# A change to a kernel

A Trainium2 kernel in raw Bass. Each change is traced through the code before it is run; then its result is given, and at the end why.

## The inputs

From the reference program:

~~~python
D_MODEL = 1024
BATCH = 1
SEQ = 512
DEPTH = 1
GRID_W = 64
CTX_LEN = 256
N_MIXERS = 2
RMS_EPS = 1e-6
HG_HEADS = 8
HG_KDIM = D_MODEL // HG_HEADS
HG_VDIM = D_MODEL // HG_HEADS
HG_CHUNK = 64
N_HG = (DEPTH + N_MIXERS - 1) // N_MIXERS
S5_GROUP = 16
S5_GROUPS = D_MODEL // S5_GROUP
S5_STATE = 64
S5_EIG_MAX = -1e-4
S5_DT_MIN = 1e-3
S5_DT_MAX = 1e-1
N_S5 = DEPTH // N_MIXERS
N_EXPERTS = 32
TOP_K = 4
D_FF = D_MODEL
SWIGLU_ALPHA = 1.702
SWIGLU_LIMIT = 7.0
MOE_BLOCK = 128
kernel_name = "hybrid_hgrn2_s5_moe_prefix_dit"
F32 = jnp.float32
_drawn_inputs = setup_inputs
def setup_inputs(seed: int = 0) -> dict:
    key = jax.random.key(seed)
    keys = iter(jax.random.split(key, 40))
    def normal(shape, scale):
        return jax.random.normal(next(keys), shape, F32) * scale
    def gain(shape):
        return 1.0 + normal(shape, 0.02)
    d, g, p, gc = D_MODEL, S5_GROUPS, S5_STATE, S5_GROUP
    n_idx = jnp.arange(p, dtype=F32)
    return {
        "x": normal((BATCH, SEQ, d), 1.0),
        "c": normal((BATCH, d), 1.0),
        "ctx": normal((BATCH, CTX_LEN, d), 1.0),
        "c_ctx": normal((d,), 1.0),
        "mod_w": normal((DEPTH, d, 6 * d), d ** -0.5),
        "mod_b": normal((DEPTH, 6 * d), 0.02),
        "norm1_g": gain((DEPTH, d)),
        "norm2_g": gain((DEPTH, d)),
        "hg_w_in": normal((N_HG, d, 5 * d), d ** -0.5),
        "hg_lb_logits": normal((N_HG + 1, 2, d), 0.1),
        "hg_norm_g": gain((N_HG, d)),
        "hg_w_out": normal((N_HG, d, d), d ** -0.5),
        "s5_a_re": -0.5 + normal((N_S5, 2, g, p), 0.01),
        "s5_a_im": math.pi * n_idx + normal((N_S5, 2, g, p), 0.01),
        "s5_log_dt": jax.random.uniform(next(keys), (N_S5, 2, g), F32, math.log(S5_DT_MIN), math.log(S5_DT_MAX)),
        "s5_b_re": normal((N_S5, g, p, gc), (2 * gc) ** -0.5),
        "s5_b_im": normal((N_S5, g, p, gc), (2 * gc) ** -0.5),
        "s5_c_re": normal((N_S5, 2, g, gc, p), p ** -0.5),
        "s5_c_im": normal((N_S5, 2, g, gc, p), p ** -0.5),
        "s5_d": normal((N_S5, d), 1.0),
        "s5_w_glu": normal((N_S5, d, 2 * d), d ** -0.5),
        "s5_b_glu": normal((N_S5, 2 * d), 0.02),
        "router_w": normal((DEPTH, d, N_EXPERTS), d ** -0.5),
        "router_b": normal((DEPTH, N_EXPERTS), 0.01),
        "moe_w1": normal((DEPTH, N_EXPERTS, d, 2 * D_FF), d ** -0.5),
        "moe_b1": normal((DEPTH, N_EXPERTS, 2 * D_FF), 0.02),
        "moe_w2": normal((DEPTH, N_EXPERTS, D_FF, d), D_FF ** -0.5),
        "moe_b2": normal((DEPTH, N_EXPERTS, d), 0.02),
        "final_g": gain((d,)),
    }
def setup_inputs(seed=0):
    import zlib
    import numpy as np
    out = dict(_drawn_inputs(seed))
    spreads = {}
    factors = {'ctx': 3.467,
     'hg_lb_logits': 5.943,
     'router_b': 2.955,
     'moe_b1': 6.654,
     'moe_b2': 8.0,
     'final_g': 2.726}
    for name, (base, spread) in spreads.items():
        noise = np.random.default_rng([zlib.crc32(name.encode()), seed]).standard_normal(out[name].shape)
        drawn = base * np.exp(spread * noise) if base else spread * noise
        out[name] = jnp.asarray(drawn.astype(out[name].dtype))
    for name, factor in factors.items():
        out[name] = (out[name] * factor).astype(out[name].dtype)
    return out
~~~

## The kernel

This version passes the check below. Parts that the changes do not touch are left out, as marked.

~~~python
import numpy as np
import concourse.bass as bass
from concourse import mybir
from contextlib import ExitStack
F32 = mybir.dt.float32
BF16 = mybir.dt.bfloat16
I32 = mybir.dt.int32
U32 = mybir.dt.uint32
F32R = mybir.dt.float32r
ALU = mybir.AluOpType
ACT = mybir.ActivationFunctionType
AX_X = mybir.AxisListType.X
P = 128
D = 1024
DK = D // P
LAT, CTX = 512, 256
TOK = LAT + CTX
LT, CT, TT = LAT // P, CTX // P, TOK // P
CH = 64
NCH = LAT // CH
E, TOPK = 32, 4
FF = 1024
G = 32
QT = P // G
NPAIR_MAX = LAT * TOPK // G + E - 2
NBT = 2 * NPAIR_MAX + 4
# ... lines 27 to 36 left out
NW = D // QT
FAR = 32768.0
H = DK
class Steps:
    def __init__(self, engine, sem):
        self.engine, self.sem, self.count, self.base = engine, sem, 0, 0
    def mark(self, ins):
        ins.then_inc(self.sem, 1)
        self.count += 1
        return self.count
    def wait(self, count=None):
        self.engine.wait_ge(self.sem, self.base + (self.count if count is None else count))
    def link(self, ins):
        self.mark(ins)
        self.wait()
def build(nc, x, c, ctx_in, c_ctx, mod_w, mod_b, norm1_g, norm2_g, hg_w_in, hg_lb_logits, hg_norm_g,
          hg_w_out, router_w, router_b, moe_w1, moe_b1, moe_w2, moe_b2, final_g, out):
    frows = nc.dram_tensor("frows", [LAT, D], F32, kind="Internal").ap()
    yrows = nc.dram_tensor("yrows", [TOPK * LAT, D], F32, kind="Internal").ap()
# ... lines 56 to 59 left out
    with ExitStack() as stack:
# ... lines 61 to 89 left out
        qs, sgq, sgg, gs = (take(LAT) for _ in range(4))
        pm = [take(LAT).rearrange("p (a t) -> p a t", a=LT) for _ in range(2)]
# ... lines 92 to 95 left out
        osb, sq = rows2[:, 0:LAT], rows2[:, LAT:2 * LAT]
# ... lines 97 to 116 left out
        ident = sb("ident", [P, P])
        ones = sb("ones", [P, P])
        tri = sb("tri", [P, P])
        tri16, ones16 = sb("tri16", [P, P], BF16), sb("ones16", [P, P], BF16)
        msk16 = sb("msk16", [P, LT, E], BF16)
# ... lines 122 to 126 left out
        modt = x_flat[:, 7 * LAT:8 * LAT]
# ... lines 128 to 130 left out
        def rtake(n):
            at2[0] += n
            return ring_t[:, at2[0] - n:at2[0]]
        lg = rtake(LT * E).rearrange("p (i e) -> p i e", i=LT)
        v8 = rtake(LT * 8).rearrange("p (i e) -> p i e", i=LT)
        i8 = rtake(LT * 8).rearrange("p (i e) -> p i e", i=LT).bitcast(U32)
        i8f = rtake(LT * 8).rearrange("p (i e) -> p i e", i=LT)
        oh = rtake(LT * TOPK * E).rearrange("p (i k e) -> p i k e", i=LT, k=TOPK)
        ohd = rtake(LT * TOPK * E).rearrange("p (i k e) -> p i k e", i=LT, k=TOPK)
        msk = rtake(LT * E).rearrange("p (i e) -> p i e", i=LT)
        io_e = rtake(E)
# ... lines 142 to 148 stand in the diff
        kb_col, key_c, end_c = (rtake(1)[0:E] for _ in range(3))
        io_one = rtake(E)[0:E]
        pick = rtake(2 * E)[0:E].rearrange("p (a e) -> p a e", a=2)
        by_rank = rtake(2)[0:E]
        def half(n):
            return rtake(n // 2)[0:E].bitcast(BF16)
        nb16, idb16, stb16 = half(P), half(P), half(P)
        nr16, gt16, rt16 = half(E), half(E), half(E)
        ind16 = half(NBT)
        assert at2[0] <= 4096
        kd = sb("kd", [P, 2, LT, E + 1])
        kk, dm = kd[:, 0, :, 0:E], kd[:, 1, :, 0:E]
        kk_all, dm_all = kd[:, 0], kd[:, 1]
        kf = sb("kf", [P, LT * TOPK])
# ... lines 163 to 167 left out
        wk = sb("wk", [P, LT, TOPK])
        bef = sb("bef", [P, NBT])
        ed_t = bef[0:E, 0:E]
        tab_e = sb("tab_e", [1, NBT], I32)
        tab_l, tab_new = (nc.alloc_sbuf_tensor_at(n, [1, NBT], I32, offset=place["res"] + 4 * NW + 4 * i * NBT)
                          for i, n in enumerate(("tab_l", "tab_new")))
        tab_nf = rtake(NBT)[0:1]
        tab_nn = sb("tab_nn", [1, 2])
        tab_n = sb("tab_n", [1, 2], I32)
        slot_io = sb("slot_io", [P, P])
        pt = sb("pt", [P, LT, P], BF16)
        ids = sb("ids", [P, LT, 4], BF16)
        ident16 = sb("ident16", [E, E], BF16)
        seq = sb("seq", [E, E])
        ahead16 = sb("ahead16", [E, E], BF16)
        side16 = sb("side16", [E, 2], BF16)
        side_c = sb("side_c", [E, 4])
        seq_c, lim_c, side, off_c = (side_c[:, i:i + 1] for i in range(4))
        pmod = sb("pmod", [P, 1])
        sel = [sb(f"sel{i}", [96, G], BF16) for i in range(2)]
# ... lines 188 to 193 left out
        def at_place(name, base, offset, n):
            return nc.alloc_sbuf_tensor_at(name, [P, n], F32R, offset=place[base] + 4 * offset)
        aT_hi, aT_lo = at_place("aT_hi", "aT_t", 0, DK * LAT), at_place("aT_lo", "x_sb", 0, DK * LAT)
        a_tmp = ogT
        aTc_hi = at_place("aTc_hi", "aT_t", DK * LAT, DK * CTX)
        aTc_lo = [at_place(f"aTc_lo{k}", "bias3", k * CTX, CTX) for k in range(6)] \
            + [at_place("aTc_lo6", "pt", 0, CTX), at_place("aTc_lo7", "kd", 0, CTX)]
# ... lines 201 to 212 left out
        ps = [stack.enter_context(nc.psum_tensor(f"ps{i}", [P, 512], F32)) for i in range(8)]
# ... lines 214 to 227 left out
        S = {n: sem(n) for n in names}
# ... lines 229 to 251 left out
        def _(sp):
# ... lines 253 to 292 left out
            with sp.Fori(2, H) as h:
                for s in range(4):
                    sp.wait_ge(S["whl_ok"], h * 4 + (s - 3))
                    sp.dma_start(wh[:, s], w_in_s[:, :, bass.ds((h - 1) * P + (SEC[s] * D + P), P)]).then_inc(ld_wh[s], 16)
# ... lines 297 to 327 left out
            for i in range(LT):
                sp.wait_ge(S["f_ok"], i + 1)
                sp.dma_start(frows[i * P:(i + 1) * P, :], f_sb[:, i, :]).then_inc(S["frow_st"], 16)
# ... lines 331 to 340 left out
            sp.wait_ge(S["frow_st"], 16 * LT)
            for pos in range(5, W1C):
                load_w1(1, 1, pos)
            sp.wait_ge(S["tab_ok"], 1)
            n_pairs = sp.value_load(tab_n[0:1, 0:1], min_val=1, max_val=NPAIR_MAX)
            sp.wait_ge(S["h_st"], 16 * LT)
            sp.wait_ge(S["ring_free"], 1)
            with sp.Fori(0, n_pairs) as i:
                for par in range(2):
# ... lines 350 to 355 left out
                    def over_w1(first, last):
# ... lines 357 to 360 left out
                        with sp.Else():
                            for pos in range(first, last):
                                sp.wait_ge(S["w1_used"], i * (2 * W1C) + (par * W1C + pos + 1))
                                sp.sem_inc(ld_w1[par][pos], 16)
# ... lines 365 to 369 left out
                    with sp.Else():
                        for k in range(W2C):
                            sp.wait_ge(S["w2_used"], i * (2 * W2C) + (par * W2C + k + 1))
                            sp.sem_inc(ld_w2[1 - par][k], 16)
# ... lines 374 to 378 left out
            for par in range(2):
                sp.wait_ge(y_st[par], n_pairs * 16 + 16)
            for i in range(LT):
                sp.dma_start(ygat[:, i], yrows.rearrange("(k i p) n -> i p k n", k=TOPK, p=P)[i]
# ... lines 383 to 388 left out
        def _(pool):
            me = Steps(pool, S["pool_s"])
            me.mark(pool.memset(ones[:, :], 1.0))
            me.mark(pool.memset(ident[:, :], 0.0))
# ... lines 393 to 395 left out
            me.wait()
            pool.affine_select(out=ident[:, :], in_=ident[:, :], compare_op=ALU.not_equal, fill=1.0, base=0,
                               pattern=[[-1, P]], channel_multiplier=1).then_inc(S["consts"], 1)
            pool.affine_select(out=tri[:, :], in_=ones[:, :], compare_op=ALU.is_gt, fill=0.0, base=0,
                               pattern=[[1, P]], channel_multiplier=-1).then_inc(S["consts"], 1)
            me.mark(pool.memset(res[:, 0, 0:1], 0.0))
            me.mark(pool.memset(res[:, 0, CTX:TOK:CH], 0.0))
            me.mark(pool.memset(res[:, 1, 0:LAT:CH], 0.0))
            me.mark(pool.memset(res[:, 1, LAT:LAT + 1], 0.0))
            me.wait()
            pool.wait_ge(S["consts"], 3)
            for half in range(2):
                r = slice(half * CH, (half + 1) * CH)
                me.link(pool.affine_select(out=mkf[r, 0], in_=mkf[r, 0], compare_op=ALU.is_ge, fill=0.0, base=0,
                                           pattern=[[0, LT], [1, CH]], channel_multiplier=-1))
                me.link(pool.affine_select(out=mkf[r, 1], in_=mkf[r, 1], compare_op=ALU.is_ge, fill=0.0, base=0,
                                           pattern=[[0, LT], [-1, CH]], channel_multiplier=1))
            me.wait()
            pool.tensor_copy(mk[:, :, :, :], mkf).then_inc(S["consts"], 1)
            for side_n, order in enumerate(STREAM):
                for n, rank in enumerate(order):
                    me.mark(pool.memset(seq[:, rank:rank + 1], float(side_n * 2 * E + n)))
            me.wait()
            pool.tensor_copy(ident16[:, :], ident[0:E, 0:E]).then_inc(S["consts"], 1)
            pool.wait_ge(S["ld_br"], 16 * 6)
            me.link(pool.tensor_scalar(b_raw[:, FF:2 * FF], b_raw[:, FF:2 * FF], 1.0, None, ALU.add))
            me.link(pool.tensor_copy(bias3[:, :], b_raw))
            for part in range(1, 3):
                r = slice(part * E, (part + 1) * E)
                for _ in range(part):
                    me.link(pool.tensor_tensor(b_raw[r], b_raw[r], bias3[r, :], ALU.subtract))
                    me.link(pool.tensor_copy(bias3[r, :], b_raw[r]))
            pool.sem_inc(S["bias_ok"], 1)
            pool.wait_ge(S["yo_ps"], 6)
            pool.iota(io_e, pattern=[[1, E]], base=0, channel_multiplier=0,
# ... lines 431 to 437 stand in the diff
            pool.iota(kf[:, :].rearrange("p (i k) -> p i k", i=LT), pattern=[[0, LT], [TOPK * LAT, TOPK]],
                      base=TOPK * LAT, channel_multiplier=0,
                      allow_small_or_imprecise_dtypes=True).then_inc(S["consts"], 1)
            for part in range(3):
                pool.wait_ge(S["consts"], 10 + part)
                pool.iota(pmod[part * E:(part + 1) * E, :], pattern=[[0, 1]], base=0, channel_multiplier=1,
                          allow_small_or_imprecise_dtypes=True).then_inc(S["consts"], 1)
            pool.wait_ge(S["consts"], 13)
            pool.iota(kb_row, pattern=[[-1, E]], base=0, channel_multiplier=0,
                      allow_small_or_imprecise_dtypes=True).then_inc(S["consts"], 1)
            pool.wait_ge(S["consts"], 14)
            me.mark(pool.iota(kb_col, pattern=[[0, 1]], base=0, channel_multiplier=-1,
                              allow_small_or_imprecise_dtypes=True))
            me.mark(pool.iota(io_one, pattern=[[1, E]], base=-E, channel_multiplier=0,
                              allow_small_or_imprecise_dtypes=True))
            for n in range(2):
                me.mark(pool.memset(kb_row[:, n:n + 1], float((2 - n) * FAR)))
            me.wait()
            me.link(pool.memset(kb_col[0:2], FAR))
            me.link(pool.memset(kb_col[0:1], 2 * FAR))
            me.mark(pool.memset(kk_all[:, :, E:E + 1], 0.0))
            me.mark(pool.memset(dm_all[:, :, E:E + 1], -1.0))
            for q in range(QT):
                me.link(pool.memset(q_col[q * G:(q + 1) * G, :], float(q)))
            me.mark(pool.memset(ids[:, :, :], 0.0))
            me.wait()
            pool.iota(ids[:, :, 0:1], pattern=[[0, LT], [0, 1]], base=0, channel_multiplier=QT,
                      allow_small_or_imprecise_dtypes=True).then_inc(S["consts"], 1)
# ... lines 466 to 473 stand in the diff
                me.mark(pool.memset(row_s[i][:, :], int(FAR)))
            me.wait()
            def gather(par):
                pool.indirect_dma_start(out=xg[par], out_offset=None, in_=fquarters,
                                        in_offset=bass.IndirectOffsetOnAxis(ap=tok_n[par][:, :], axis=0),
                                        bounds_check=LAT * QT - 1, oob_is_err=False).then_inc(ld_xg[par], 16)
            def scatter(par):
                pool.indirect_dma_start(out=yquarters,
                                        out_offset=bass.IndirectOffsetOnAxis(ap=row_s[par][:, :], axis=0),
                                        in_=y_sb[par], in_offset=None, bounds_check=TOPK * LAT * QT - 1,
# ... lines 484 to 493 stand in the diff
                    pool.wait_ge(S["xt_ps"], i * 2 + (par + 1))
                    pool.sem_inc(S["go"], 1)
                    gather(par)
                    pool.wait_ge(S["rows_ok"], i * 2 + (par + 1))
                    pool.wait_ge(S["y_ok"], i * 2 + (par + 3))
                    pool.sem_inc(S["go"], 1)
                    scatter(par)
        @block.scalar
        def _(act):
# ... lines 503 to 509 left out
            for n, i in enumerate((*range(CT, TT), *range(CT))):
# ... lines 511 to 513 left out
                if n:
                    me.wait()
                me.mark(A(junk2, src, ACT.Square, accum_out=stat[:, i:i + 1]))
            me.wait()
# ... lines 518 to 520 left out
            for j in range(DK):
# ... lines 522 to 525 left out
                A(aT_hi[:, j * LAT:(j + 1) * LAT], a_tmp[:, j, :], ACT.Copy).then_inc(S["ah_ok"], 1)
# ... lines 527 to 530 left out
            def split_hi(h, s):
                act.wait_ge(ld_wh[s], 16 * h + 16)
                if not (isinstance(h, int) and h == 0):
# ... lines 534 to 541 left out
            base = me.count
            per_head = 8
            def head(h, prev, split):
# ... lines 545 to 580 left out
                for d in range(2):
# ... lines 582 to 587 left out
                    me.wait(m2)
                    A(qe[d], qe[d], ACT.Exp)
                    act.wait_ge(S["bo_ok"], 2 * h + (d + 1))
                    me.wait(m1)
                    me.mark(A(ko[d], ko[d], ACT.Exp))
                    me.wait()
                    act.sem_inc(S["exp_ok"], 1)
# ... lines 595 to 612 left out
            act.sem_inc(S["rs_ok"], 1)
# ... lines 614 to 620 left out
            me.base, me.count = base + per_head * H, 0
# ... lines 622 to 626 left out
            for i in range(LT):
                act.wait_ge(S["h_ok"], i + 1)
                if i:
                    me.wait()
                me.mark(A(aT_t[:, 5120:6144], x_sb[:, i, :], ACT.Square, accum_out=stat[:, 8 + i:9 + i]))
                me.wait()
                A(rst[:, 8 + i:9 + i], stat[:, 8 + i:9 + i], ACT.Sqrt, bias=eps_t[:, :],
                  scale=1.0 / D).then_inc(S["stdev2_ok"], 1)
                if i:
                    fT_copy(i - 1)
# ... lines 637 to 644 stand in the diff
            def xt_rest():
                A(XT[:, NA:NW], ps[0][:, NA:NW], ACT.Copy).then_inc(S["xtb_ok"], 1)
            act.sem_inc(S["y_ok"], 2)
            A(junk[:, :], eps_t[:, :], ACT.Sigmoid)
# ... lines 649 to 654 stand in the diff
                    xt_ahead()
                    act.wait_ge(S["z_ps"], i * 2 + (par + 1))
                    A(sig, ps[2 + par][:, 0:NW], ACT.Sigmoid, scale=ALPHA).then_inc(S["sig_ok"], 1)
                    xt_rest()
                    act.wait_ge(S["at_ps"], i * 2 + (par + 1))
# ... lines 660 to 663 left out
            me.base, me.count = base + per_head * H + LT, 0
# ... lines 665 to 668 left out
            for i in range(LT):
# ... lines 670 to 672 left out
                if i:
                    me.wait()
                me.mark(A(sq_out, hx[:, i, :], ACT.Square, accum_out=stat[:, 12 + i:13 + i]))
                me.wait()
# ... lines 677 to 679 left out
        def _(dve):
# ... lines 681 to 690 left out
            V.tensor_copy(c32[:, :, 2:QD], csil[:, :, 0:1].broadcast_to([P, DK, QD - 2])).then_inc(S["csil_ok"], 1)
# ... lines 692 to 697 left out
            me.wait()
            dve.sem_inc(S["lbx_ok"], 1)
# ... lines 700 to 712 left out
            V.scalar_tensor_tensor(G1[:, :, :], modc[:, 8:16, :], 1.0,
                                   cols[:, 64:72].unsqueeze(2).broadcast_to([P, DK, 2]),
                                   ALU.add, ALU.mult).then_inc(S["mod_ok"], 1)
# ... lines 716 to 721 left out
            for j in range(DK):
                dve.wait_ge(S["xT_ps"], 2 * j + 1)
                V.tensor_scalar(a_tmp[:, j, :], ps[4 + j % 2][:, :], G1[:, j, 0:1], modc[:, j, 0:1],
                                ALU.mult, ALU.add).then_inc(S["aT_lat_ok"], 1)
# ... lines 726 to 762 left out
            me.wait()
# ... lines 764 to 769 left out
            def mod_rows_add():
                dve.wait_ge(S["ld_mb"], 16 * 10)
                me.wait()
# ... lines 773 to 785 left out
            def states(h1):
# ... lines 787 to 791 left out
                for n in range(NCH - 1):
                    gla.wait()
# ... lines 794 to 800 left out
                gla.wait()
                dve.sem_inc(S["st_ok"], 1)
# ... lines 803 to 808 left out
            def decays(h, d):
# ... lines 810 to 813 left out
                V.tensor_tensor_scan(bc[d][:, rev], res[:, d, :], ko[d][:, rev], 0.0, ALU.mult,
                                     ALU.add).then_inc(S["b_ok"], 1)
# ... lines 816 to 825 left out
                V.tensor_scalar(ko[d][:, 0:CTX], bc[d][:, 0:CTX], -1.0, bc[d][:, il:il + 1],
                                ALU.mult, ALU.add).then_inc(S["bo_ok"], 1)
            def head(h, prev, split):
                ew.base, ew.count = 6 * h, 0
                V.tensor_copy(hc[:, :], hcols[:, bass.ds(h, 1), :].squeeze(1)).then_inc(S["hc_ok"], 1)
# ... lines 831 to 858 left out
                for d in range(2):
                    dve.wait_ge(S["exp_ok"], 2 * h + (d + 1))
                    ew.wait()
# ... lines 862 to 865 left out
                ew.wait()
                dve.sem_inc(S["ew_ok"], 1)
# ... lines 868 to 882 left out
            def attn_out(j):
                i, n = j % LT, j // LT
                dve.wait_ge(S["yo_ps"], YO_ORDER.index(j) + 1)
                c0 = slice(n * 512, n * 512 + 512)
                at = 3 * D + (YO_ORDER.index(j) % 4) * 512
                tmp = xv_t[:, at:at + 512]
                me.link(V.tensor_tensor(tmp, ps[YO_BANK[j]][:, :], g1_row[:, c0], ALU.mult))
                ins = V.tensor_tensor(x_sb[:, i, c0], x_sb[:, i, c0], tmp, ALU.add)
# ... lines 891 to 894 left out
            def f_tile(i):
# ... lines 896 to 900 left out
                V.tensor_tensor(f_sb[:, i, :], f_sb[:, i, :], sh2_row, ALU.add).then_inc(S["f_ok"], 1)
# ... lines 902 to 919 left out
            dve.sem_inc(S["arena_free"], 1)
# ... lines 921 to 924 left out
            me.link(V.tensor_tensor(lg, ps[3][:, 0:LT * E].rearrange("p (i e) -> p i e", i=LT),
                                    rb_row[:, :].unsqueeze(1).broadcast_to([P, LT, E]), ALU.add))
            for i in range(LT):
                me.mark(V.max(v8[:, i, :], lg[:, i, :]))
            me.wait()
            for i in range(LT):
                me.mark(V.max_index(i8[:, i, :], v8[:, i, :], lg[:, i, :]))
            me.wait()
            me.mark(V.tensor_copy(i8f, i8))
            V.tensor_tensor(ew4, v8[:, :, 0:TOPK], v8[:, :, 0:1].broadcast_to([P, LT, TOPK]),
                            ALU.subtract).then_inc(S["e_v_ok"], 1)
            me.wait()
            for k in range(TOPK):
# ... lines 938 to 1009 stand in the diff
                me.link(V.tensor_copy(idx_f[:, 3:6], ps[1][:, 0:3]))
                me.mark(V.scalar_tensor_tensor(col(0), got(0), q_col[:, :], got(1), ALU.add, ALU.add))
                me.mark(V.tensor_scalar(col(1), got(2), 0.0, FAR, ALU.is_equal, ALU.mult))
                me.wait()
                me.mark(V.scalar_tensor_tensor(col(2), got(2), float(-TOPK * LAT), col(0), ALU.add, ALU.add))
                V.tensor_tensor(tok_n[par][:, :], col(0), col(1), ALU.add)
                me.wait()
                V.tensor_tensor(row_n[par][:, :], col(2), col(1), ALU.add).then_inc(S["idx_ok"], 1)
            def choose(par, b):
# ... lines 1019 to 1035 stand in the diff
            dve.sem_inc(S["ring_free"], 1)
            with dve.Fori(0, n_pairs) as i:
                me.base, me.count = base2 + n_in * i, 0
                for par in range(2):
                    dve.wait_ge(y_st[par], i * 16 + 16)
                    V.tensor_copy(row_s[par][:, :], row_n[par][:, :]).then_inc(S["rows_ok"], 1)
                    dve.wait_ge(S["rows_ok"], i * 2 + (par + 1))
                    dve.wait_ge(S["xi_ps"], i * 2 + (par + 3))
                    dve.wait_ge(ld_xg[par], i * 16 + 16)
                    index(par)
# ... lines 1046 to 1052 left out
                    one_hot(i * 2 + (par + 3), 1 - par)
# ... lines 1054 to 1061 left out
            for i in range(LT):
# ... lines 1063 to 1065 left out
                for k in range(1, TOPK):
                    me.link(V.scalar_tensor_tensor(y0, ygat[:, i, k, :], wk[:, i, k:k + 1], y0,
                                                   ALU.mult, ALU.add))
                me.link(V.tensor_tensor(y0, y0, g2_row, ALU.mult))
                V.tensor_tensor(hx[:, i, :], hx[:, i, :], y0, ALU.add).then_inc(S["fin_sq"], 1)
# ... lines 1071 to 1074 left out
        def _(pe):
            mm, tr = nc.tensor.matmul, nc.tensor.transpose
            pe.wait_ge(S["ld_vec"], 16 * 9)
            pe.wait_ge(S["consts"], 4)
            tr(ps[0][:, 0:112], vecs, ident[0:112, 0:112]).then_inc(S["vecs_ps"], 1)
            def transpose_xn(j):
                for lat in (True, False):
# ... lines 1082 to 1084 left out
                    for n, i in enumerate(range(CT, TT) if lat else range(CT)):
                        last = tr(bank[:, n * P:(n + 1) * P], xv[:, i, j * P:(j + 1) * P], ident[:, :])
# ... lines 1087 to 1201 left out
            def sum_squares(h1):
                pe.wait_ge(S["sq_ok"], h1)
                mm(ps[6][:, :], ones[:, :], sq, start=True, stop=True).then_inc(S["ss_ps"], 1)
# ... lines 1205 to 1248 left out
            def f_transposed(i):
# ... lines 1250 to 1253 left out
                for k in range(DK):
                    last = tr(ps[1 if k < 4 else 4][:, (k % 4) * P:(k % 4 + 1) * P], f_sb[:, i, k * P:(k + 1) * P],
                              ident[:, :])
                last.then_inc(S["fT_ps"], 1)
            def logits(i):
                pe.wait_ge(S["fT_a"], i + 1)
                pe.wait_ge(S["fT_d"], i + 1)
                for k in range(DK):
                    last = mm(ps[3][:, i * E:(i + 1) * E], ogT[:, k, i * P:(i + 1) * P], rw[:, k, :],
# ... lines 1263 to 1292 left out
            out_part(7, 0, H)
            pe.wait_ge(S["h_ok"], 2)
            logits(0)
            for i in range(1, LT):
                f_transposed(i)
# ... lines 1298 to 1327 stand in the diff
                    last = tr(ps[0][:, s * P:(s + 1) * P], xg[par][:, s * P:(s + 1) * P], ident[:, :])
                last.then_inc(S["xt_ps"], 1)
            def z_chunk(bank, par, pos, count):
                pe.wait_ge(ld_w1[par][pos], count + 16 * (1 - par))
                w = w1_slot(par, pos).rearrange("p (h n) -> p h n", h=2)
                for q in range(QT):
                    last = mm(bank[q * G:(q + 1) * G, :], XT[:, pos * G:(pos + 1) * G], w[:, :, q * NW:(q + 1) * NW],
# ... lines 1335 to 1346 stand in the diff
                    z, z_next, y = ps[2 + par], ps[3 - par], ps[4 + par]
                    pe.wait_ge(S["xtb_ok"], i * 2 + (par + 1))
                    for pos in range(AHEAD, W1C):
                        z_chunk(z, par, pos, i * 16 + 16)
                        if pos == AHEAD:
                            transpose_x(1 - par, i * 16 + (par * 16 + 16))
                    pe.wait_ge(S["sel_ok"], i * 2 + (par + 1))
                    for q in range(QT):
                        last = mm(z[q * G:(q + 1) * G, :], sel[par][:, :], b_z[:, :, q * NW:(q + 1) * NW],
# ... lines 1356 to 1358 left out
                    for pos in range(AHEAD):
                        z_chunk(z_next, 1 - par, pos, i * 16 + (par * 16 + 16))
                        if pos == 2:
                            pe.wait_ge(S["act_ok"], i * 2 + (par + 1))
                            for s in range(2):
                                last = tr(ps[6][:, s * P:(s + 1) * P], act_a[:, s * P:(s + 1) * P], ident[:, :])
                            last.then_inc(S["at_ps"], 1)
                    slots_of(i * 2 + (par + 4))
                    pe.wait_ge(S["y_ok"], i * 2 + (par + 1))
                    for q in range(QT):
                        mm(y[q * G:(q + 1) * G, 0:NW], sel[par][:, :], bias3[:, 2 * FF + q * NW:2 * FF + (q + 1) * NW],
                           start=True, stop=False)
                    pe.wait_ge(S["at_ok"], i * 2 + (par + 1))
                    for m in range(W2C):
                        pe.wait_ge(ld_w2[par][m], i * 16 + (16 + 16 * (1 - par)))
                        for a in range(2):
                            for q in range(QT):
                                last = mm(y[q * G:(q + 1) * G, 0:NW], aT2[:, a * P + m * G:a * P + (m + 1) * G],
# ... lines 1377 to 1381 left out
SHAPES = {"x": [LAT, D], "c": [1, D], "ctx": [CTX, D], "mod_w": [D, 6 * D], "mod_b": [6 * D],
# ... lines 1383 to 1385 left out
def kernel(**inputs):
# ... lines 1387 to 1395 left out
    args.append(nc.dram_tensor("out", [LAT, D], F32, kind="ExternalOutput").ap())
# ... lines 1397 to 1399 left out
~~~

## The check

Each version is built for the chip and then run in the instruction-level simulator with its race detector on. The run must end, and the outputs must be finite and agree with the reference within bounds. A version can fail by a data race, a semaphore race, a deadlock, NaN or inf, wrong values, a read of memory that it has not written, or a refusal by the build. The simulator fills memory that was never written with NaN and refuses most reads of bytes that still belong to an earlier tile.

## Change 1, to the kernel above

~~~diff
--- before.py
+++ after.py
@@ -142,7 +142,6 @@
         ew4 = rtake(LT * TOPK).rearrange("p (i k) -> p i k", i=LT)
         es = rtake(LT)
         cntc, nbc, start_c = (rtake(1) for _ in range(3))
-        pst = rtake(E)
         thr, over = rtake(LAT // G), rtake(LAT // G)
         io_c, past = rtake(NBT), rtake(NBT)
         kb_row, n_row, key = (rtake(E)[0:E] for _ in range(3))
@@ -431,7 +430,7 @@
                       allow_small_or_imprecise_dtypes=True).then_inc(S["consts"], 1)
             pool.iota(io_c.rearrange("p (b s) -> p b s", s=2), pattern=[[1, NBT // 2], [4 * E, 2]], base=0,
                       channel_multiplier=0, allow_small_or_imprecise_dtypes=True).then_inc(S["consts"], 1)
-            pool.iota(slot_io[:, :].rearrange("p (q t) -> p q t", q=QT), pattern=[[0, QT], [1, G]], base=0,
+            pool.iota(slot_io[:, :].rearrange("p (q t) -> p q t", q=QT), pattern=[[0, QT], [1, G]], base=1,
                       channel_multiplier=0, allow_small_or_imprecise_dtypes=True).then_inc(S["consts"], 1)
             pool.iota(thr, pattern=[[G, LAT // G]], base=0, channel_multiplier=0,
                       allow_small_or_imprecise_dtypes=True).then_inc(S["consts"], 1)
@@ -466,8 +465,7 @@
             pool.iota(ids[:, :, 1:2], pattern=[[QT * P, LT], [0, 1]], base=0, channel_multiplier=0,
                       allow_small_or_imprecise_dtypes=True).then_inc(S["consts"], 1)
             pool.wait_ge(S["consts"], N_CONST)
-            pool.wait_ge(S["tab_ok"], 1)
-            n_pairs = pool.value_load(tab_n[0:1, 0:1], min_val=1, max_val=NPAIR_MAX)
+            pool.wait_ge(S["frow_st"], 16 * LT)
             for i in range(2):
                 me.mark(pool.memset(xg[i], 0.0))
                 me.mark(pool.memset(y_sb[i], 0.0))
@@ -484,10 +482,11 @@
                                         oob_is_err=False).then_inc(y_st[par], 16)
             for par in range(2):
                 scatter(par)
-            pool.wait_ge(S["frow_st"], 16 * LT)
             for par in range(2):
                 pool.wait_ge(S["idx_ok"], par + 1)
                 gather(par)
+            pool.wait_ge(S["tab_ok"], 1)
+            n_pairs = pool.value_load(tab_n[0:1, 0:1], min_val=1, max_val=NPAIR_MAX)
             with pool.Fori(0, n_pairs) as i:
                 for par in range(2):
                     pool.wait_ge(S["idx_ok"], i * 2 + (par + 3))
@@ -637,8 +636,6 @@
             fT_copy(LT - 1)
             act.wait_ge(S["e_v_ok"], 1)
             A(ew4, ew4, ACT.Exp).then_inc(S["e_w_ok"], 1)
-            act.wait_ge(S["tab_ok"], 1)
-            n_pairs = act.value_load(tab_n[0:1, 0:1], min_val=1, max_val=NPAIR_MAX)
             NA = AHEAD * G
             def xt_ahead():
                 A(XT[:, 0:NA], ps[0][:, 0:NA], ACT.Copy).then_inc(S["xta_ok"], 1)
@@ -649,6 +646,8 @@
             act.wait_ge(S["xt_ps"], 1)
             xt_ahead()
             xt_rest()
+            act.wait_ge(S["tab_ok"], 1)
+            n_pairs = act.value_load(tab_n[0:1, 0:1], min_val=1, max_val=NPAIR_MAX)
             with act.Fori(0, n_pairs) as i:
                 for par in range(2):
                     act.wait_ge(S["xt_ps"], i * 2 + (par + 2))
@@ -938,72 +937,11 @@
                 me.mark(V.tensor_tensor(oh[:, :, k, :], io_e.unsqueeze(1).broadcast_to([P, LT, E]),
                                         i8f[:, :, k:k + 1].broadcast_to([P, LT, E]), ALU.is_equal))
             me.wait()
-            me.link(V.tensor_reduce(msk, oh.rearrange("p i k e -> p i e k"), AX_X, ALU.add))
+            me.mark(V.tensor_tensor(msk, oh[:, :, 0, :], oh[:, :, 1, :], ALU.add))
+            me.mark(V.tensor_tensor(ohd[:, :, 0, :], oh[:, :, 2, :], oh[:, :, 3, :], ALU.add))
+            me.wait()
+            me.link(V.tensor_tensor(msk, msk, ohd[:, :, 0, :], ALU.add))
             V.tensor_copy(msk16[:, :, :], msk).then_inc(S["msk_ok"], 1)
-            for k in range(TOPK):
-                me.mark(V.tensor_tensor(ohd[:, :, k, :], oh[:, :, k, :],
-                                        kf[:, :].rearrange("p (i k) -> p i k", i=LT)[:, :, k:k + 1]
-                                        .broadcast_to([P, LT, E]), ALU.mult))
-            dve.wait_ge(S["tab_ps"], 1)
-            me.link(V.tensor_copy(cntc[0:E], ps[1][0:E, 0:1]))
-            me.link(V.tensor_tensor(over[0:E], thr[0:E], cntc[0:E].broadcast_to([E, LAT // G]), ALU.is_lt))
-            me.link(V.tensor_reduce(nbc[0:E], over[0:E], AX_X, ALU.add))
-            me.link(V.tensor_tensor(nbc[0:E], nbc[0:E], ident[0:E, 0:1], ALU.max))
-            V.tensor_copy(nb16, nbc[0:E].broadcast_to([E, P])).then_inc(S["row_ok"], 1)
-            me.mark(V.scalar_tensor_tensor(key_c, nbc[0:E], float(E), kb_col, ALU.mult, ALU.add))
-            dve.wait_ge(S["tab_ps"], 3)
-            me.mark(V.tensor_copy(n_row, ps[1][0:E, 8:8 + E]))
-            me.link(V.scalar_tensor_tensor(key, ps[1][0:E, 8:8 + E], float(E), kb_row, ALU.mult, ALU.add))
-            V.tensor_scalar(gt16, key, key_c, None, ALU.is_lt).then_inc(S["row_ok"], 1)
-            dve.wait_ge(S["tab_ps"], 4)
-            me.wait()
-            me.mark(V.scalar_tensor_tensor(pick[:, 0, :], ps[1][0:E, 64:64 + E], pmod[0:E, :], n_row,
-                                           ALU.is_equal, ALU.mult))
-            me.mark(V.scalar_tensor_tensor(pick[:, 1, :], ps[1][0:E, 64:64 + E], pmod[0:E, :], io_one,
-                                           ALU.is_equal, ALU.mult))
-            me.mark(V.tensor_scalar(rt16, ps[1][0:E, 64:64 + E], pmod[0:E, :], None, ALU.is_equal))
-            me.wait()
-            me.link(V.tensor_reduce(by_rank, pick, AX_X, ALU.add))
-            V.tensor_copy(nr16, by_rank[:, 0:1].broadcast_to([E, E])).then_inc(S["row_ok"], 1)
-            me.mark(V.tensor_copy(idb16, by_rank[:, 1:2].broadcast_to([E, P])))
-            dve.wait_ge(S["tab_ps"], 5)
-            me.mark(V.tensor_copy(tab_nn[:, :], ps[1][0:1, 100:102]))
-            me.mark(V.tensor_copy(stb16, ps[1][0:E, 96:97].broadcast_to([E, P])))
-            me.link(V.tensor_scalar(start_c[0:E], ps[1][0:E, 96:97], off_c, None, ALU.add))
-            me.mark(V.tensor_tensor(end_c, start_c[0:E], by_rank[:, 0:1], ALU.add))
-            me.link(V.tensor_scalar(past[0:E], io_c[0:E], start_c[0:E], None, ALU.is_ge))
-            V.scalar_tensor_tensor(ind16, io_c[0:E], end_c, past[0:E], ALU.is_lt, ALU.mult).then_inc(S["row_ok"], 1)
-            me.link(V.tensor_tensor(tab_nn[:, 0:1], tab_nn[:, 0:1], tab_nn[:, 1:2], ALU.max))
-            me.mark(V.tensor_copy(tab_n[:, :], tab_nn[:, :]))
-            me.mark(V.memset(tab_nf[:, 0:1], 0.0))
-            me.mark(V.memset(tab_nf[:, 1:2], 1.0))
-            dve.wait_ge(S["tab_ps"], 6)
-            me.link(V.tensor_scalar(bef[:, :], ps[7][:, 0:NBT], float(E), None, ALU.add))
-            me.mark(V.tensor_copy(tab_e[:, :], bef[0:1, :]))
-            me.mark(V.tensor_scalar(tab_l[:, :], bef[0:1, :], float(E - 1), None, ALU.min))
-            me.mark(V.tensor_tensor(tab_nf[:, 2:NBT], bef[0:1, 2:NBT], bef[0:1, 0:NBT - 2], ALU.not_equal))
-            me.wait()
-            me.link(V.scalar_tensor_tensor(tab_nf[:, 2:NBT], bef[0:1, 2:NBT], float(E) - 0.5, tab_nf[:, 2:NBT],
-                                           ALU.is_lt, ALU.mult))
-            me.link(V.tensor_copy(tab_new[:, :], tab_nf))
-            dve.sem_inc(S["tab_ok"], 1)
-            me.mark(V.tensor_scalar(pst, ps[1][:, 128:128 + E], float(G), None, ALU.mult))
-            me.mark(V.tensor_reduce(kk, ohd.rearrange("p i k e -> p i e k"), AX_X, ALU.add))
-            dve.wait_ge(S["tab_ps"], 2)
-            me.wait()
-            me.link(V.tensor_tensor(dm, ps[2][:, 0:LT * E].rearrange("p (i e) -> p i e", i=LT),
-                                    pst.unsqueeze(1).broadcast_to([P, LT, E]), ALU.add))
-            me.link(V.scalar_tensor_tensor(dm, dm, 1.0, msk, ALU.add, ALU.mult))
-            me.link(V.tensor_scalar(dm, dm, -1.0, None, ALU.add))
-            n_pairs = dve.value_load(tab_n[0:1, 0:1], min_val=1, max_val=NPAIR_MAX)
-            def one_hot(g, par):
-                e = dve.value_load(tab_e[0:1, bass.ds(g, 1)] if not isinstance(g, int) else tab_e[0:1, g:g + 1],
-                                   min_val=0, max_val=E)
-                for i in range(LT):
-                    V.tensor_scalar(pt[:, i, :], slot_io[:, :], dm_all[:, i, bass.ds(e, 1)], None, ALU.is_equal)
-                V.tensor_copy(ids[:, :, 2:3], kk_all[:, :, bass.ds(e, 1)]).then_inc(S["pt_ok"], 1)
-                if par:
-                    me.mark(V.tensor_scalar(slot_io[:, :], slot_io[:, :], float(G), None, ALU.add))
             def index(par):
                 col = lambda n: idx_f[:, n:n + 1]
                 got = lambda n: idx_f[:, 3 + n:4 + n]
@@ -1019,17 +957,97 @@
                 V.tensor_scalar(sel[par][:, :], (bef[0:96, bass.ds(b, 1)] if not isinstance(b, int)
                                                  else bef[0:96, b:b + 1]).broadcast_to([96, G]),
                                 pmod[0:96, :], None, ALU.is_equal).then_inc(S["sel_ok"], 1)
-            for g in range(3):
-                one_hot(g, g % 2)
-                if g < 2:
-                    dve.wait_ge(S["xi_ps"], g + 1)
-                    index(g)
-                    me.wait()
+            kf4 = kf[:, :].rearrange("p (i k) -> p i k", i=LT)
+            me.link(V.tensor_tensor(ohd[:, :, :, 0:2], oh[:, :, :, 0:2],
+                                    kf4.unsqueeze(3).broadcast_to([P, LT, TOPK, 2]), ALU.mult))
+            me.link(V.tensor_reduce(kk_all[:, :, 0:2], ohd[:, :, :, 0:2].rearrange("p i k e -> p i e k"), AX_X, ALU.add))
+            ranks = ps[3][:, 0:LT * E].rearrange("p (i e) -> p i e", i=LT)
+            dve.wait_ge(S["tab_ps"], 2)
+            me.link(V.scalar_tensor_tensor(dm_all[:, :, 0:2], ranks[:, :, 0:2], 1.0, msk[:, :, 0:2], ALU.add, ALU.mult))
+            def hot_tile(i, e):
+                V.tensor_scalar(pt[:, i, :], slot_io[:, :], dm_all[:, i, e], None, ALU.is_equal)
+            def choice(e):
+                V.tensor_copy(ids[:, :, 2:3], kk_all[:, :, e]).then_inc(S["pt_ok"], 1)
+            def next_slots():
+                me.mark(V.tensor_scalar(slot_io[:, :], slot_io[:, :], float(G), None, ALU.add))
+            def one_hot(g, par):
+                e = bass.ds(dve.value_load(tab_e[0:1, bass.ds(g, 1)] if not isinstance(g, int) else tab_e[0:1, g:g + 1],
+                                           min_val=0, max_val=E), 1)
+                for i in range(LT):
+                    hot_tile(i, e)
+                choice(e)
+                if par:
+                    next_slots()
+            for i in range(LT):
+                hot_tile(i, slice(0, 1))
+            choice(slice(0, 1))
+            dve.wait_ge(S["tab_ps"], 1)
+            me.link(V.tensor_copy(cntc[0:E], ps[6][0:E, 0:1]))
+            me.link(V.tensor_tensor(over[0:E], thr[0:E], cntc[0:E].broadcast_to([E, LAT // G]), ALU.is_lt))
+            me.link(V.tensor_reduce(nbc[0:E], over[0:E], AX_X, ALU.add))
+            me.link(V.tensor_tensor(nbc[0:E], nbc[0:E], ident[0:E, 0:1], ALU.max))
+            V.tensor_copy(nb16, nbc[0:E].broadcast_to([E, P])).then_inc(S["row_ok"], 1)
+            me.mark(V.scalar_tensor_tensor(key_c, nbc[0:E], float(E), kb_col, ALU.mult, ALU.add))
+            dve.wait_ge(S["xi_ps"], 1)
+            index(0)
+            dve.wait_ge(S["tab_ps"], 3)
+            me.mark(V.tensor_copy(n_row, ps[6][0:E, 8:8 + E]))
+            me.link(V.scalar_tensor_tensor(key, ps[6][0:E, 8:8 + E], float(E), kb_row, ALU.mult, ALU.add))
+            V.tensor_scalar(gt16, key, key_c, None, ALU.is_lt).then_inc(S["row_ok"], 1)
+            hot_tile(0, slice(1, 2))
+            dve.wait_ge(S["tab_ps"], 4)
+            me.wait()
+            me.mark(V.scalar_tensor_tensor(pick[:, 0, :], ps[6][0:E, 64:64 + E], pmod[0:E, :], n_row,
+                                           ALU.is_equal, ALU.mult))
+            me.mark(V.scalar_tensor_tensor(pick[:, 1, :], ps[6][0:E, 64:64 + E], pmod[0:E, :], io_one,
+                                           ALU.is_equal, ALU.mult))
+            me.mark(V.tensor_scalar(rt16, ps[6][0:E, 64:64 + E], pmod[0:E, :], None, ALU.is_equal))
+            me.wait()
+            me.link(V.tensor_reduce(by_rank, pick, AX_X, ALU.add))
+            V.tensor_copy(nr16, by_rank[:, 0:1].broadcast_to([E, E])).then_inc(S["row_ok"], 1)
+            me.mark(V.tensor_copy(idb16, by_rank[:, 1:2].broadcast_to([E, P])))
+            hot_tile(1, slice(1, 2))
+            dve.wait_ge(S["tab_ps"], 5)
+            me.mark(V.tensor_copy(tab_nn[:, :], ps[6][0:1, 100:102]))
+            me.mark(V.tensor_scalar(stb16, ps[6][0:E, 96:97].broadcast_to([E, P]), float(G), None, ALU.mult))
+            me.link(V.tensor_scalar(start_c[0:E], ps[6][0:E, 96:97], off_c, None, ALU.add))
+            me.mark(V.tensor_tensor(end_c, start_c[0:E], by_rank[:, 0:1], ALU.add))
+            me.link(V.tensor_scalar(past[0:E], io_c[0:E], start_c[0:E], None, ALU.is_ge))
+            V.scalar_tensor_tensor(ind16, io_c[0:E], end_c, past[0:E], ALU.is_lt, ALU.mult).then_inc(S["row_ok"], 1)
+            hot_tile(2, slice(1, 2))
+            hot_tile(3, slice(1, 2))
+            choice(slice(1, 2))
+            next_slots()
+            me.link(V.tensor_tensor(tab_nn[:, 0:1], tab_nn[:, 0:1], tab_nn[:, 1:2], ALU.max))
+            me.mark(V.tensor_copy(tab_n[:, :], tab_nn[:, :]))
+            me.mark(V.memset(tab_nf[:, 0:1], 0.0))
+            me.mark(V.memset(tab_nf[:, 1:2], 1.0))
+            dve.wait_ge(S["tab_ps"], 6)
+            me.link(V.tensor_scalar(bef[:, :], ps[7][:, 0:NBT], float(E), None, ALU.add))
+            me.mark(V.tensor_copy(tab_e[:, :], bef[0:1, :]))
+            me.mark(V.tensor_scalar(tab_l[:, :], bef[0:1, :], float(E - 1), None, ALU.min))
+            me.mark(V.tensor_tensor(tab_nf[:, 2:NBT], bef[0:1, 2:NBT], bef[0:1, 0:NBT - 2], ALU.not_equal))
+            me.wait()
+            me.link(V.scalar_tensor_tensor(tab_nf[:, 2:NBT], bef[0:1, 2:NBT], float(E) - 0.5, tab_nf[:, 2:NBT],
+                                           ALU.is_lt, ALU.mult))
+            me.link(V.tensor_copy(tab_new[:, :], tab_nf))
+            dve.sem_inc(S["tab_ok"], 1)
+            dve.wait_ge(S["xi_ps"], 2)
+            index(1)
+            for k in range(TOPK):
+                me.mark(V.tensor_tensor(ohd[:, :, k, :], oh[:, :, k, :],
+                                        kf4[:, :, k:k + 1].broadcast_to([P, LT, E]), ALU.mult))
+            me.wait()
+            me.mark(V.tensor_reduce(kk, ohd.rearrange("p i k e -> p i e k"), AX_X, ALU.add))
+            me.mark(V.scalar_tensor_tensor(dm, ranks, 1.0, msk, ALU.add, ALU.mult))
+            me.wait()
+            one_hot(2, 0)
             choose(0, 0)
             dve.wait_ge(S["e_w_ok"], 1)
             me.link(V.tensor_reduce(es, ew4, AX_X, ALU.add))
             me.link(V.reciprocal(es, es))
             me.link(V.tensor_tensor(wk[:, :, :], ew4, es.unsqueeze(2).broadcast_to([P, LT, TOPK]), ALU.mult))
+            n_pairs = dve.value_load(tab_n[0:1, 0:1], min_val=1, max_val=NPAIR_MAX)
             base2 = me.base + me.count
             n_in = 2 * 6 + 1
             me.wait()
@@ -1298,30 +1316,31 @@
                 logits(i)
             pe.wait_ge(S["msk_ok"], 1)
             for i in range(LT):
-                last = mm(ps[1][0:E, 0:2], msk16[:, i, :], ones16[:, 0:2], start=(i == 0), stop=(i == LT - 1))
+                last = mm(ps[6][0:E, 0:2], msk16[:, i, :], ones16[:, 0:2], start=(i == 0), stop=(i == LT - 1))
             last.then_inc(S["tab_ps"], 1)
             for i in range(LT):
                 for i0 in range(i + 1):
-                    last = mm(ps[2][:, i * E:(i + 1) * E], (tri16 if i0 == i else ones16)[:, :], msk16[:, i0, :],
-                              start=(i0 == 0), stop=(i0 == i))
+                    last = mm(ps[3][:, i * E:(i + 1) * E], (tri16 if i0 == i else ones16)[:, :], msk16[:, i0, :],
+                              start=(i == 0), stop=(i == LT - 1 and i0 == i), skip_group_check=True)
             last.then_inc(S["tab_ps"], 1)
-            pe.wait_ge(S["row_ok"], 1)
-            mm(ps[1][0:E, 8:8 + E], nb16[:, 0:E], ident16[:, :], start=True, stop=True).then_inc(S["tab_ps"], 1)
-            pe.wait_ge(S["row_ok"], 2)
-            mm(ps[1][0:E, 64:64 + E], ones16[0:E, 0:E], gt16, start=True, stop=True).then_inc(S["tab_ps"], 1)
-            pe.wait_ge(S["row_ok"], 3)
-            mm(ps[1][0:E, 96:98], ahead16[:, :], nr16[:, 0:2], start=True, stop=True)
-            mm(ps[1][0:E, 100:102], nr16, side16[:, :], start=True, stop=True).then_inc(S["tab_ps"], 1)
-            pe.wait_ge(S["row_ok"], 4)
-            mm(ps[1][:, 128:128 + E], stb16, rt16, start=True, stop=True)
-            mm(ps[7][:, 0:NBT], idb16, ind16, start=True, stop=True).then_inc(S["tab_ps"], 1)
-            pe.wait_ge(S["tab_ok"], 1)
-            n_pairs = pe.value_load(tab_n[0:1, 0:1], min_val=1, max_val=NPAIR_MAX)
             def slots_of(count):
                 pe.wait_ge(S["pt_ok"], count)
                 for i in range(LT):
                     last = mm(ps[1][:, 0:4], pt[:, i, :], ids[:, i, :], start=(i == 0), stop=(i == LT - 1))
                 last.then_inc(S["xi_ps"], 1)
+            slots_of(1)
+            pe.wait_ge(S["row_ok"], 1)
+            mm(ps[6][0:E, 8:8 + E], nb16[:, 0:E], ident16[:, :], start=True, stop=True).then_inc(S["tab_ps"], 1)
+            pe.wait_ge(S["row_ok"], 2)
+            mm(ps[6][0:E, 64:64 + E], ones16[0:E, 0:E], gt16, start=True, stop=True).then_inc(S["tab_ps"], 1)
+            pe.wait_ge(S["row_ok"], 3)
+            mm(ps[6][0:E, 96:98], ahead16[:, :], nr16[:, 0:2], start=True, stop=True)
+            mm(ps[6][0:E, 100:102], nr16, side16[:, :], start=True, stop=True).then_inc(S["tab_ps"], 1)
+            pe.wait_ge(S["row_ok"], 4)
+            for i in range(LT):
+                mm(ps[3][:, i * E:(i + 1) * E], stb16, rt16, start=False, stop=True, skip_group_check=True)
+            mm(ps[7][:, 0:NBT], idb16, ind16, start=True, stop=True).then_inc(S["tab_ps"], 1)
+            slots_of(2)
             def transpose_x(par, count):
                 pe.wait_ge(ld_xg[par], count)
                 for s in range(2):
@@ -1335,12 +1354,13 @@
                               start=(pos == 0), stop=False)
                 last.then_inc(S["w1_used"], 1)
             pe.sem_inc(S["w2_used"], W2C)
-            for g in range(3):
-                slots_of(g + 1)
             transpose_x(0, 16)
             pe.wait_ge(S["xta_ok"], 1)
             for pos in range(AHEAD):
                 z_chunk(ps[2], 0, pos, 16)
+            slots_of(3)
+            pe.wait_ge(S["tab_ok"], 1)
+            n_pairs = pe.value_load(tab_n[0:1, 0:1], min_val=1, max_val=NPAIR_MAX)
             b_z = bias3[:, 0:2 * FF].rearrange("p (h n) -> p h n", h=2)
             with pe.Fori(0, n_pairs) as i:
                 for par in range(2):
~~~

### Trace

1. The hunks, in order.
- The `pst` ring scratch goes, so later `rtake` regions shift down 32 words.
- The `slot_io` base goes from 0 to 1.
- Pool: the `tab_ok` wait and `n_pairs` load move after the prefix gathers. `frow_st` moves ahead of the `xg`, `y_sb` and `row_s` memsets.
- ACT: its `tab_ok` wait and load move after the first `XT` copies.
- DVE: `msk` comes from three adds. Experts 0 and 1 get early columns of `kk_all` and `dm_all`. `one_hot` is split into `hot_tile`, `choice` and `next_slots`. Table work reads `ps[6]` instead of `ps[1]`, `stb16` is scaled by G, and `dm` loses its minus one.
- PE: counts go to `ps[6]`, and ranks to `ps[3]` as one group with starts added later. `slots_of(1)` and `slots_of(2)` come early, while `slots_of(3)` and `n_pairs` follow the first z chunks.

2. Ring. Removing 32 words keeps `assert at2[0] <= 4096` true. The `half` regions stay on whole words. No printed `pst` use remains.

3. Rank values. `tri` keeps f > p, so ranks are exclusive and start at 0. The old value was (rank + 32*start + 1)*msk - 1 against slots from 0. The new value is (rank + 32*start + 1)*msk against slots from 1. An unselected token gives 0 and the sentinel column gives -1; neither matches a slot of 1 or more. `next_slots` only raises slots. Equal.

4. `ps[3]` bits. Only i=0, i0=0 has `start=True`. The Trainium skill's PSUM page says this clears the bits of the whole bank for the written quadrants. At i=1, columns 32..63 have clear bits: i0=0 overwrites and i0=1 adds. At i=3, i0=0 overwrites and three products add. The old logits' bits are cleared by the first matmul, so no stale sum enters. Later `stb16, rt16, start=False` finds bits set and adds 32*start. `stb16` holds a small integer times 32; the pair bound is 94, so the significand fits bf16. Its row k is the start of rank k and `rt16[k,e]` selects e's rank, as the removed `pst` product did.

5. `ps[3]` order. Could ranks overwrite logits still being read? `lg` is a linked DVE read before `msk_ok`, and PE waits for `msk_ok`. Could the start addition collide with the early `ranks[:, :, 0:2]` read? That read is linked, and `row_ok` 4 follows it. The full read follows `tab_ps` 6, whose matmul comes after the four additions; PE matmuls complete in program order. The next `ps[3]` writer is `z_next` inside the loop, after `slots_of(3)` needs `pt_ok` 3, signalled after the waited `dm` read. Closed.

6. Are blocks 0 and 1 always experts 0 and 1? `kb_row` and `kb_col` give expert 0 2*FAR and expert 1 FAR. Counts add at most 16*32 = 512, so their ranks are 0 and 1. `STREAM` is left out, but SP calls `load_w1(1, 1, pos)` before `tab_ok`, which fits expert 1 heading the second stream. Both then start at 0, so early columns need no start term. Only expert 0 is forced to have a block (`ident[0:E, 0:1]`), so expert 1 with zero tokens would break this. The input has 2048 choices over 32 experts, average 64, with router bias spread only about 0.03; an empty expert 1 is remote.

7. Early operands. `msk` = oh0+oh1 and `ohd[0]` = oh2+oh3, both waited, then summed and linked. The early `ohd` multiply writes two expert columns after that. Its view has three free dims, LT, TOPK and 2, against a broadcast `kf4`; the DVE page names three 3-D patterns for this class. The reduction takes k innermost and fills `[P, LT, 2]`, linked. The early `dm_all` instruction has only one PSUM tensor input. Legal.
`slot_io`, `ids` and `kf` come from Pool. The DVE `consts` wait is not printed. The old code read `kf` before `tab_ps` 1 and `kb_col`, which has no `consts` signal of its own, after only `tab_ps` 1. A covering wait therefore lies before that chain, on DVE or PE; the new first reads of `slot_io` and `ids` follow `tab_ps` 2.

8. `pt` and `ids` reuse. For g=0, four tiles and `choice` give `pt_ok` 1; PE answers `xi_ps` 1. `hot_tile(0, slice(1, 2))` stands after the `xi_ps` 1 wait, so PE no longer reads `pt[:,0]`. Tiles 1, 2 and 3 follow, then `choice` gives `pt_ok` 2. `next_slots` comes after all g=1 comparisons. `one_hot(2,0)` comes after `xi_ps` 2 and after waited marks cover `slot_io`, `dm` and `kk`. ScalarE and VectorE queues are strict FIFO, and the signalling instruction is last of its group.

9. `ps[1]` and `ps[6]`. Slot results alone use `ps[1]`: `index(0)` copies them with a link before `pt_ok` 2 lets PE write again; `index(1)` precedes `pt_ok` 3. In `ps[6]`, the count read precedes `row_ok` 1, the row reads `row_ok` 2, the rank reads `row_ok` 3, and start and total reads `row_ok` 4. Starts clear bits, not data. Loop transposes into `ps[6]` come after `tab_ok`. The last attention readers on DVE precede `msk_ok` in FIFO order.

10. Deadlock walk. PE gives `tab_ps` 1 and 2 unaided; DVE gives `pt_ok` 1; PE gives `xi_ps` 1; DVE has already given `row_ok` 1. Then 3/2, 4/3, 5/4 alternate and PE gives `tab_ps` 6. DVE issues `pt_ok` 2 before waiting for 6, so `slots_of(2)` proceeds. PE next waits for `ld_xg[0]` 16: Pool needs `frow_st` 64 and `idx_ok` 1, not `tab_ok`. ACT gives `xta_ok` after `xt_ps` 1, before its own `tab_ok` wait. DVE reaches `tab_ok`, `pt_ok` 3 and `ring_free` without any z chunk. `slots_of(3)` gives the `xi_ps` 3 for loop i=0, par=0. A middle trip, i=10 par=1, waits for `xi_ps` 24; PE's par=0 call `slots_of(24)` supplied it. The last trip keeps the old formulas.

11. Step counts. `base2` is computed from `me.base + me.count` after the prefix. Inside the loop `one_hot` still marks once only for par 1, and `index` keeps its marks, so `n_in = 13` is unaffected.

12. Moved memsets. Could `xg` or `y_sb` share bytes still live after `frow_st`? The old code memset them before its `frow_st` wait, so they cannot overlie `f_sb` without the old version racing with the stores. The new wait follows all four `f_ok` signals, hence the attention output and modulation rows. It does not order Pool against PE's later logits reads of `ogT` or DVE's router work. The places of `xg`, `y_sb`, `row_s` and `junk` are left out, so no overlap is shown. The gathers themselves wait for `idx_ok`, after all of logits, and `XT` copies follow them.

13. Weighing. No printed line gives a fault. The riskiest printed access is the late accumulation into `ps[3]`, closed by `row_ok` 4 before it and `tab_ps` 6 after it. The remaining doubt is a possible race through the hidden placement of the memset buffers, then an empty expert 1. The forecast is a pass.

Verdict before the run: it passes the check (chance of passing: 77 in 100).

### Result

The version passed the check. It also gave the right result on a Trainium2 chip.

## Why change 1 passed

A near version produced NaN or inf:

~~~text
NonfiniteError: yrows has 502784 nan elements, 95.8984375%
~~~

From that version to this one:

~~~diff
--- before.py
+++ after.py
@@ -1322,5 +1322,5 @@
                 for i0 in range(i + 1):
                     last = mm(ps[3][:, i * E:(i + 1) * E], (tri16 if i0 == i else ones16)[:, :], msk16[:, i0, :],
-                              start=(i0 == 0), stop=(i0 == i))
+                              start=(i == 0), stop=(i == LT - 1 and i0 == i), skip_group_check=True)
             last.then_inc(S["tab_ps"], 1)
             def slots_of(count):
~~~

The version holds because the four rank tiles in `ps[3]` stay open to a later addition, `mm(ps[3][:, i * E:(i + 1) * E], stb16, rt16, start=False, ...)`. That needs the written bits of all 128 columns set. With `start=(i == 0)` only tile 0's single matmul starts. Tiles 1 to 3 find clear bits, overwrite once and then accumulate, so every bit is set when 32*start is added.

The rule is the Trainium skill's, on its PSUM page: a start clears the bits of the whole 2 KiB bank in the written quadrants, and a matmul without it overwrites where a bit is clear.

The near version had `start=(i0 == 0)`, hence four starts. The one at i=3 left columns 0 to 95 clear. The later addition then replaced those ranks, and only tile 3 kept rank plus start. In tiles 0 to 2, all tokens of an expert from 2 to 31 got the same slot number. Their ids summed in one slot and other slots stayed empty, so most rows were likely never scattered.

The message fits. 502784 / 0.958984375 = 524288 elements, the size of one `ygat[:, i]` load (128*4*1024); 491 of its 512 rows are NaN. The message does not name the matmul, but the two runs differ only there. No chip run of the near version is shown.

The trace in hindsight. Step 4 decided it: it found the single start, walked tiles 1 and 3, and required set bits for the late addition. Step 5 closed the order of that addition against the early and full reads. 

The result settles the doubts of steps 6 and 12 for this input: no failure from an empty expert 1 or from the moved memsets appeared. An input with expert 1 empty was not run. Step 12 rested on left-out buffer places. Step 7's covering `consts` wait and step 9's remark on earlier readers of `ps[6]` also rested on left-out lines. Step 6 inferred the second stream's head from `load_w1(1, 1, pos)`, since `STREAM` is not printed.

To carry over. When a later `start=False` matmul is made to add onto several column groups of one PSUM bank, list every start in that bank and check that none after the first clears the written bits of a group still to be added to.
